# A change to a kernel

A Trainium2 kernel in Tile for eight cores. Each change is traced through the code before it is run; then its result is given, and at the end why.

## The inputs

From the reference program:

~~~python
D_MODEL = 1024
BATCH = 1
SEQ = 256
DEPTH = 2
CHUNK = 64
HEAD_DIM = 64
EPS = 1e-6
ATTN_HEADS = 8
ATTN_WIDTH = ATTN_HEADS * HEAD_DIM
LEFT_CHUNKS = 8
BAND_CHUNKS = LEFT_CHUNKS + 1
BAND_LEN = BAND_CHUNKS * CHUNK
MAX_REL = 128
REL_TABLE = MAX_REL + CHUNK
SSM_WIDTH = D_MODEL // 4
SSM_GROUP = 16
SSM_GROUPS = SSM_WIDTH // SSM_GROUP
SSM_STATE = 64
DT_MIN = 1e-3
DT_MAX = 1e-1
RET_HEADS = 4
RET_WIDTH = RET_HEADS * HEAD_DIM
ROPE_BASE = 10000.0
MIX_WIDTH = ATTN_WIDTH + SSM_WIDTH + RET_WIDTH
IN_WIDTH = 3 * ATTN_WIDTH + SSM_WIDTH + 4 * RET_WIDTH
N_GROUPS = 4
EXPERTS_PER_GROUP = 8
N_EXPERTS = N_GROUPS * EXPERTS_PER_GROUP
TOP_K = 2
EXPERT_FF = 256
kernel_name = "hybrid_streaming_encoder_hmoe"
~~~

The reference program's inputs, by name, type and shape, before any split over the cores:

~~~text
x: bfloat16 [1, 256, 1024]
c: bfloat16 [1, 1024]
norm1_g: bfloat16 [2, 1024]
norm2_g: bfloat16 [2, 1024]
w_ada: bfloat16 [2, 1024, 6144]
b_ada: bfloat16 [2, 6144]
w_in: bfloat16 [2, 1024, 2816]
attn_rel_bias: bfloat16 [2, 8, 192]
ssm_a_re: bfloat16 [2, 16, 64]
ssm_a_im: bfloat16 [2, 16, 64]
ssm_log_dt: bfloat16 [2, 16]
ssm_b_re: bfloat16 [2, 16, 64, 16]
ssm_b_im: bfloat16 [2, 16, 64, 16]
ssm_c_re: bfloat16 [2, 16, 16, 64]
ssm_c_im: bfloat16 [2, 16, 16, 64]
ssm_d: bfloat16 [2, 256]
ssm_w_glu: bfloat16 [2, 256, 256]
ssm_b_glu: bfloat16 [2, 256]
ret_gn_g: bfloat16 [2, 256]
w_out: bfloat16 [2, 1024, 1024]
moe_w_group: bfloat16 [2, 1024, 4]
moe_b_group: bfloat16 [2, 4]
moe_w_expert: bfloat16 [2, 1024, 32]
moe_b_expert: bfloat16 [2, 32]
moe_w_gate: bfloat16 [2, 32, 1024, 256]
moe_w_up: bfloat16 [2, 32, 1024, 256]
moe_w_down: bfloat16 [2, 32, 256, 1024]
final_g: bfloat16 [1024]
~~~

## The kernel

This version passes the check below. Parts that the changes do not touch are left out, as marked.

~~~python
import math
import numpy as np
import ml_dtypes
import concourse.bass as bass
from concourse import mybir
BF = mybir.dt.bfloat16
F32 = mybir.dt.float32
I32 = mybir.dt.int32
E = mybir.EngineType
A = mybir.ActivationFunctionType
O = mybir.AluOpType
X = mybir.AxisListType.X
RG = [list(range(8))]
CORES = ("core_a", "core_b", "hbm")
EPS = 1e-6
MAGIC = 12582912.0
C1 = 6.28125
C2 = 2.0 * math.pi - C1
TWO_PI = 6.2831845
CAP = 64
def input_shard_spec():
    return {
# ... lines 23 to 51 left out
    lg = np.log1p(-np.exp2(-5.0 - np.arange(4)))
# ... lines 53 to 60 left out
def kernel(tc, ins, outs):
# ... lines 62 to 66 left out
    scr = nc.dram_tensor("rb_scratch", [2, 512], BF)
    pid = nc.sync.partition_id()
    V, S, G, PE, SP = nc.vector, nc.scalar, nc.gpsimd, nc.tensor, nc.sync
    sync = mybir.DependencyInfo(mybir.DependencyClass.Sync, mybir.DependencyReason.DATA)
    def tt(o, a, b, op, e=None):
        return (e or V).tensor_tensor(out=o, in0=a, in1=b, op=op)
    def ts(o, a, s1, op0, s2=None, op1=None, e=None):
        kw = {} if op1 is None else dict(op1=op1)
        return (e or V).tensor_scalar(out=o, in0=a, scalar1=s1, scalar2=s2, op0=op0, **kw)
    def stt(o, a, s, b, op0, op1):
        return V.scalar_tensor_tensor(out=o, in0=a, scalar=s, in1=b, op0=op0, op1=op1)
    with (
# ... lines 79 to 82 left out
    ):
        def ps(dt=F32, name="ps"):
            return pm.tile([128, 512 if dt == F32 else 1024], dt, name=name, tag="ps")
        modp = [kp.tile([128, 8, n], F32, name=f"modp{i}") for i, n in enumerate((16, 32, 16, 32))]
        yts = [kp.tile([128, 2, 32], BF, name=f"yts{l}") for l in range(2)]
        h2k = [[kp.tile([128, 2, 512], BF, name=f"h2k{l}{j}") for j in range(2)] for l in range(2)]
        msk = [kp.tile([128, 2, 4], BF, name=f"msk{l}") for l in range(2)]
        cwk = [kp.tile([128, 2, 4], BF, name=f"cwk{l}") for l in range(2)]
        mrv = [[kp.tile([128, 8, 64], BF, name=f"mrv{l}{j}") for j in range(4)] for l in range(2)]
        prv = [[kp.tile([128, 8, 64], BF, name=f"prv{l}{j}") for j in range(4)] for l in range(2)]
        hT1 = [[kp.tile([128, 4, 256], BF, name=f"hT1_{l}{j}") for j in range(2)] for l in range(2)]
        fin = [kp.tile([128, 2, 256], BF, name=f"fin{j}") for j in range(4)]
        wrt = kp.tile([128, 8, 2, 36], BF, name="wrt")
        shared = [wrt[:]] + [t[:] for t in modp + yts + sum(prv, []) + sum(h2k, []) + msk + cwk + sum(mrv, []) + hT1[0] + hT1[1] + fin]
        with tc.collective(replica_groups=RG, shared_outs=shared, sems=len(shared)) as cc:
            nsem = [0]
            def xchg(dst, src, **kw):
                sem = cc.sems[nsem[0]]
                nsem[0] += 1
                inc = cc.remote_dma_broadcast_einops(dst, src, remote_sem=sem, **kw)
                cc.wait_inc(sem, inc, acquire=[dst])
            paced = []
            WINDOW = 6
            def pload(o, i):
                d = SP.dma_start(out=o, in_=i)
                if len(paced) >= WINDOW:
                    tc.add_manual_dep(d.ins, paced[-WINDOW].ins.name, sync, reason="pace")
                paced.append(d)
                return d
            ccol = kp.tile([128, 1], BF, name="ccol")
            SP.dma_start(out=ccol[:], in_=ins["c"][:, :].rearrange("o p -> p o"))
            wada = kp.tile([128, 6144], BF, name="wada", tag="wada")
            SP.dma_start(out=wada[:, 0:2048], in_=ins["w_ada"][0, :, 0:2048])
            xown = kp.tile([32, 1024], BF, name="xown")
            cst = kp.tile([128, 768], BF, name="cst")
            SP.dma_start(out=cst[:, 0:256], in_=cst_d[:, 0:256])
            SP.dma_start(out=xown[:], in_=ins["x"][0, bass.ds(pid * 32, 32), :])
            rb = kp.tile([2, 192], BF, name="rb")
            bgl = kp.tile([1, 2, 256], BF, name="bgl")
            are = kp.tile([128, 2], BF, name="are")
            aim = kp.tile([128, 2], BF, name="aim")
            ldt = kp.tile([128, 2], BF, name="ldt")
# ... lines 125 to 129 left out
            dmy = kp.tile([128, 4], F32, name="dmy")
            epst = kp.tile([128, 1], F32, name="epst")
            V.memset(dmy[:], 0.0)
            econ = kp.tile([128, 2], F32, name="econ")
            G.memset(econ[:], math.e)
            V.memset(epst[:], EPS)
            nhalf = kp.tile([128, 2], F32, name="nhalf")
            V.memset(nhalf[:], -0.5)
            onesrow = kp.tile([1, 32], BF, name="onesrow")
            V.memset(onesrow[:], 1.0)
            bbs = [kp.tile([128, 2, 128], BF, name=f"bb{l}") for l in range(2)]
            for l in range(2):
                V.memset(bbs[l][:], 0.0)
            cb = kp.tile([32, 2, 2, 128], BF, name="cb")
# ... lines 144 to 146 left out
            perm = kp.tile([128, 128], BF, name="perm")[:]
            anti = kp.tile([128, 128], BF, name="anti")[:]
            masked = kp.tile([1, 128], BF, name="masked")
            V.memset(masked[:], 0.0)
            V.memset(masked[:, 0:64], -30000.0)
            row64 = kp.tile([1, 64], BF, name="row64")
            V.memset(row64[:], 1.0)
            trow = kp.tile([128, 256], BF, name="trow")[:]
            slot = kp.tile([128, 4 * CAP], BF, name="slot")[:]
            full = kp.tile([128, 128], BF, name="full")[:]
            tri = kp.tile([128, 128], BF, name="tri")[:]
            G.iota(trow, pattern=[[1, 256]], base=0, channel_multiplier=0, allow_small_or_imprecise_dtypes=True)
            win = [kp.tile([128, 8, 448], BF, name="win", tag="win")]
# ... lines 160 to 176 left out
            rowsA = kp.tile([96, 128], BF, name="rowsA")
            SP.dma_start(out=rowsA[:], in_=ins["b_ada"][:, :].rearrange("l (j p) -> (l j) p", p=128))
            rowsB = kp.tile([40, 128], BF, name="rowsB")
# ... lines 180 to 183 left out
            rbx = kp.tile([2, 512], BF, name="rbx")
            hk = [kp.tile([128, 384], BF, name=f"hk{l}") for l in range(2)]
            br = kp.tile([128, 2, 2, 16], BF, name="br")
            dd = kp.tile([32, 2], BF, name="dd")
            dec = kp.tile([128, 384], BF, name="dec")
            wrs = kp.tile([128, 2, 36], BF, name="wrs")
            gng = kp.tile([128, 2, 32], BF, name="gng")
            gnh = kp.tile([128, 2, 32], F32, name="gnh")
            mod = kp.tile([128, 96], F32, name="mod")
            bada = kp.tile([128, 96], F32, name="bada")
            gvec = kp.tile([128, 40], F32, name="gvec")
            scal = kp.tile([128, 4, 8], F32, name="scal")
            cond = kp.tile([128, 1], BF, name="cond")
            small = lambda nm: kp.tile([128, 2], F32, name=nm)
            mark = {}
            fills = []
            def fill():
                if fills:
                    next(fills[0], None)
            def mod_send(i, w, c0, n, split=None, e=None):
                p = ps(name="pmod")
                def mm(a, b):
                    for j in range(a, b):
                        PE.matmul(p[:, j:j + 1], lhsT=w[:, (c0 % 48 + j) * 128:(c0 % 48 + j + 1) * 128],
                                  rhs=cond[:], start=True, stop=True)
                mm(0, split or n)
                m = kp.tile([128, n], F32, name=f"mods{i}")
                def go():
                    if split:
                        mm(split, n)
                    last = S.copy(out=m[:], in_=p[:, 0:n]) if e is S else V.tensor_copy(m[:], p[:, 0:n])
                    xchg(modp[i][:], m[:], repeat="R p f -> S p R f")
                    return last
                return go
            def mod_recv(i, c0, n):
                V.tensor_reduce(out=mod[:, c0:c0 + n], in_=modp[i][:].rearrange("p r j -> p j r"), axis=X, op=O.add)
                fill()
                tt(mod[:, c0:c0 + n], mod[:, c0:c0 + n], bada[:, c0:c0 + n], O.add)
                fill()
            def make_scale(l, which):
                sc = mod[:, l * 48 + which * 24 + 8: l * 48 + which * 24 + 16]
                stt(scal[:, l * 2 + which, :], sc, 1.0, gvec[:, which * 16 + l * 8: which * 16 + l * 8 + 8], O.add, O.mult)
                fill()
                return scal[:, l * 2 + which, :], mod[:, l * 48 + which * 24: l * 48 + which * 24 + 8]
            def warm(n):
                pw = ps(name="pw")
                for i in range(n):
                    PE.matmul(pw[:, 0:256], lhsT=ident, rhs=cst[:, 0:256], start=(i == 0), stop=(i == n - 1))
            def norm(xT, scale_shift, outs_bf, nwarm=0, r_first=False, reload=A.Exp, pre=None):
                sq = wk.tile([128, 8, 32], BF, name="nsq")
# ... lines 234 to 242 left out
                m = wk.tile([128, 32], F32, name="nms")
                S.activation(out=m[:], in_=p[:, 0:32], func=A.Sqrt, bias=epst[:])
                xs = wk.tile([128, 8, 32], F32, name="nxs")
                r = wk.tile([128, 32], F32, name="nrs")
# ... lines 247 to 264 left out
                xr = [wk.tile([128, 4, 32], F32, name=f"nxr{j}") for j in range(2)]
# ... lines 266 to 276 left out
            def send_h1(l, xT, reload=A.Exp, pre=None):
                def ss():
                    if l == 0:
                        mod_recv(0, 0, 16)
                    else:
                        return sc1
                    return make_scale(l, 0)
                h1b = [kp.tile([128, 4, 32], BF, name=f"h1b{l}{j}") for j in range(2)]
                last = norm(xT, ss, [t[:] for t in h1b], nwarm=(24 if l == 0 else 10), r_first=(l == 0), reload=reload, pre=pre)
                for j in range(2):
                    xchg(hT1[l][j][:], h1b[j][:], repeat="R p k t -> S p k (R t)")
                return last
            cosT, ssA, ssB = [], [], []
            def ssm_tables(l, inter=iter(())):
                for _ in ssm_tables2(l, inter):
                    pass
                return tabfin[0]
            tabfin = []
            def ssm_tables2(l, inter=iter(())):
                c2 = kp.tile([128, 512], BF, name=f"cosT{l}")
                s2 = kp.tile([128, 512], BF, name=f"sinA{l}")
                s3 = kp.tile([128, 512], BF, name=f"sinB{l}")
                jobs = [(c2[:, 0:256], 0.25), (s2[:, 0:256], 0.0)]
                fs = [wk.tile([128, 256], F32, name=f"scf256{i}", tag=f"scf256{i}") for i in range(2)]
                ks = [wk.tile([128, 256], F32, name=f"sck256{i}", tag=f"sck256{i}") for i in range(2)]
# ... lines 302 to 315 left out
                def fin():
                    G.tensor_copy(c2[:, 256:512], c2[:, 0:256])
                    ts(s2[:, 256:512], s2[:, 0:256], -1.0, O.mult, e=G)
                    G.tensor_copy(s3[:, 0:256], s2[:, 0:256])
                    G.tensor_copy(s3[:, 256:512], s2[:, 0:256])
                tabfin.append(fin)
            def ssm_weights(l):
                bb = bbs[l]
                t1 = wk.tile([128, 2, 16], F32, name="bt1")
                t2 = wk.tile([128, 2, 16], F32, name="bt2")
                ts(t1[:], br[:, l], wr[:, l:l + 1], O.mult)
                ts(t2[:], br[:, l], wi[:, l:l + 1], O.mult)
                for g in range(2):
                    q = slice(g * 64, (g + 1) * 64)
                    o = bb[q].rearrange("p j (c f) -> p j c f", c=4)[:, :, :, g * 16:(g + 1) * 16]
                    four = lambda x: x.unsqueeze(1).to_broadcast([64, 4, 16])
                    tt(o[:, 0], four(t1[q, 0, :]), four(t2[q, 1, :]), O.subtract)
                    tt(o[:, 1], four(t1[q, 1, :]), four(t2[q, 0, :]), O.add)
            def ssm_weights_t(l):
                bb = bbs[l]
                p = ps(BF)
                bT = kp.tile([128, 256], BF, name=f"bT{l}")
# ... lines 338 to 341 left out
                cT = kp.tile([128, 3, 32], BF, name=f"cT{l}")
# ... lines 343 to 348 left out
            def ssm_skip(l):
                p = ps()
                PE.matmul(p[:, 0:32], lhsT=rep4[:], rhs=dgo[l][:], start=True, stop=True)
                dg = kp.tile([128, 32], BF, name=f"dg{l}")
                return dg, lambda: V.tensor_copy(dg[:], p[:, 0:32])
            def attn_bias(l):
                p = ps()
                PE.matmul(p[:, 0:256], lhsT=anti, rhs=hk[l][:, 128:384], start=True, stop=False)
                PE.matmul(p[:, 256:512], lhsT=anti, rhs=hk[l][:, 0:256], start=False, stop=False)
                for c in (64, 448):
                    PE.matmul(p[:, c:c + 64], lhsT=masked[:], rhs=row64[:], start=False, stop=(c == 448))
                b = kp.tile([128, 512], BF, name=f"bias{l}")
                if l == 0:
                    S.copy(out=b[:], in_=p[:])
                else:
                    V.tensor_copy(b[:], p[:])
                return b
            S.activation(out=dmy[0:1, 0:1], in_=dmy[0:1, 1:2], func=A.Tanh)
            th = kp.tile([128, 1], F32, name="cth")
            S.activation(out=th[:], in_=ccol[:], func=A.Tanh, scale=0.5)
            cf = kp.tile([128, 1], F32, name="cf")
# ... lines 370 to 381 left out
            def behind(x):
                def ld(o, i):
                    d = SP.dma_start(out=o, in_=i)
                    tc.add_manual_dep(d.ins, x.ins.name, sync, reason="behind the exchange")
                return ld
            load_win(0, behind(last), range(2, 5))
            SP.dma_start(out=wada[:, 2048:3072], in_=ins["w_ada"][0, :, 2048:3072])
            xT = kp.tile([128, 8, 32], F32, name="xT0")
# ... lines 390 to 393 left out
            def rows_in():
                pT = ps(BF)
                PE.transpose(pT[:, 0:96], rowsA[:], ident[0:96, 0:96])
                PE.transpose(pT[:, 96:136], rowsB[:], ident[0:40, 0:40])
                mark["pT"] = pT
# ... lines 399 to 441 left out
            def load_rbb():
                G.dma_start(out=rbb[:, :, 0:4], in_=ins["moe_b_group"][:, :].unsqueeze(0))
                G.dma_start(out=rbb[:, :, 4:36], in_=ins["moe_b_expert"][:, :].unsqueeze(0))
# ... lines 445 to 480 left out
            rbb = kp.tile([1, 2, 36], BF, name="rbb")
            def load_wada(l, c0, n, after=None):
                for c in range(c0, c0 + n, 1024):
                    d = pload(wada[:, c:c + 1024], ins["w_ada"][l, :, c:c + 1024])
                    if after is not None:
                        tc.add_manual_dep(d.ins, after.ins.name, sync, reason="behind the exchange")
            def load_mid(l, hook=None):
                wr = kp.tile([96, 1024], BF, name="wor", tag="wor")
                wo = kp.tile([128, 2, 1024], BF, name="wo", tag="wo")
                wg = kp.tile([128, 2, 256], BF, name="wglu", tag="wglu")
                pload(wr[0:64, :], ins["w_out"][l, bass.ds(pid * 64, 64), :])
                pload(wr[64:96, :], ins["w_out"][l, bass.ds(pid * 32 + 768, 32), :])
                if hook is not None:
                    hook()
                pload(wg[:], ins["ssm_w_glu"][l].rearrange("(q h) f -> q h f", h=2))
                for h in range(2):
                    pload(wo[:, h, :], ins["w_out"][l, 512:768].rearrange("(q h) f -> q h f", h=2)[:, h, :])
                return wr, wo, wg
            mguA = kp.tile([128, 4, 8, 2, 256], BF, name="mgu")
            mdA = kp.tile([128, 4, 2, 1024], BF, name="md")
# ... lines 501 to 518 left out
            rep4 = kp.tile([32, 128], BF, name="rep4")
            dgo = [kp.tile([32, 32], BF, name=f"dgo{l}") for l in range(2)]
            def pool_tables(part):
                if part == 1:
                    G.affine_select(out=tri, in_=full, pattern=[[1, 128]], compare_op=O.is_ge, fill=0.0, base=0, channel_multiplier=-1)
                    G.iota(slot, pattern=[[0, 4], [1, CAP]], base=1, channel_multiplier=0, allow_small_or_imprecise_dtypes=True)
                    return
                G.tensor_copy(rep4[:].rearrange("p (c m) -> p c m", c=4), ident[0:32, 0:32].unsqueeze(1).to_broadcast([32, 4, 32]))
                for l in range(2):
                    ts(dgo[l][:], ident[0:32, 0:32], dd[:, l:l + 1], O.mult, e=G)
# ... lines 529 to 532 left out
            def mixers(l, hT, w, send):
                def rhs(k):
                    return hT[k // 4][:, k % 4, :]
# ... lines 536 to 538 left out
                def proj(p_, n, c, k0):
                    for k in range(k0, k0 + 4):
                        PE.matmul(p_[0:n, 0:256], lhsT=w[:, k, c:c + n], rhs=rhs(k), start=(k == 0), stop=(k == 7))
                proj(prq, 128, 128, 0)
                def proj_u(k0):
                    for k in range(k0, k0 + 4):
                        PE.matmul(pu[(k % 4) * 32:(k % 4 + 1) * 32, 0:256], lhsT=w[:, k, 416:448], rhs=rhs(k),
                                  start=(k < 4), stop=(k >= 4))
                proj_u(0)
                proj(prq, 128, 128, 4)
                rq = wk.tile([128, 256], BF, name="rq")
# ... lines 550 to 554 left out
                u_ = wk.tile([128, 256], BF, name="u_")
# ... lines 556 to 565 left out
                r0 = wk.tile([128, 256], BF, name="r0")
                r1 = wk.tile([128, 256], BF, name="r1")
                tt(r0[:], rq[:], ct, O.mult)
                tt(r1[:], psw[:, 0:256], st, O.mult)
                q_ = wk.tile([64, 256], BF, name="q_")
                k_ = wk.tile([64, 256], BF, name="k_")
                b_ = wk.tile([128, 512], BF, name="b_", tag="b_")
# ... lines 573 to 578 left out
                qr = wk.tile([64, 256], BF, name="qr")
                kr = wk.tile([64, 256], BF, name="kr")
# ... lines 581 to 583 left out
                z0 = wk.tile([128, 512], BF, name="z0", tag="z0")
                z1 = wk.tile([128, 512], BF, name="z1", tag="z1")
                z = wk.tile([128, 512], BF, name="z", tag="z")
                x0 = wk.tile([128, 512], BF, name="x0", tag="x0")
                x1 = wk.tile([128, 512], BF, name="x1", tag="x1")
# ... lines 589 to 593 left out
                def token_major(i):
                    for k in range(8):
                        PE.matmul(ptm[:, i * 256:i * 256 + 160], lhsT=rhs(k)[:, i * 128:(i + 1) * 128],
                                  rhs=w[:, k, 256:416], start=(k == 0), stop=(k == 7))
# ... lines 598 to 606 left out
                innf = wk.tile([128, 384], F32, name="innf")
# ... lines 608 to 620 left out
                def scan(j):
                    c = slice(j * 256, (j + 1) * 256)
                    V.tensor_tensor_scan(out=z[:, c], data0=rr[:, l:l + 1].to_broadcast([128, 256]),
                                         data1=pz[:, c], initial=0.0, op0=O.mult, op1=O.add)
                inn = wk.tile([128, 384], BF, name="inn")
                tt(inn[:], innf[:], dec[:], O.mult, e=G)
                mx = wk.tile([128, 2], F32, name="mx")
                V.reduce_max(out=mx[:, 0:1], in_=pssc[:, 0:128], axis=X, negate=True)
                V.reduce_max(out=mx[:, 1:2], in_=pssc[:, 256:512], axis=X, negate=True)
                P_ = wk.tile([128, 384], BF, name="P_")
                sm = wk.tile([128, 2], F32, name="sm")
# ... lines 632 to 634 left out
                dgs = wk.tile([128, 2, 128], BF, name="dgs")
                V.reciprocal(out=sm[:], in_=sm[:])
                scan(1)
                vv = wk.tile([128, 2, 160], BF, name="vv")
                S.copy(out=vv[:], in_=ptm3[:, :, 0:160])
                gt = wk.tile([128, 2, 32], F32, name="gt")
# ... lines 641 to 645 left out
                gg = wk.tile([128, 2, 32], F32, name="gg")
# ... lines 647 to 651 left out
                mv = wk.tile([128, 2, 2], F32, name="mv")
                st6 = [wk.tile([128, 6], F32, name=f"st6{i}") for i in range(2)]
                vr = wk.tile([128, 2], F32, name="vr")
                rs = wk.tile([128, 2], F32, name="rs")
# ... lines 656 to 670 left out
                PT = wk.tile([128, 384], BF, name="PT")
                V.tensor_copy(PT[:], ppt[:, 0:384])
                warm(2)
                (msend if l == 0 else msend3)()
                if l == 0:
                    xchg(wrt[:], wrs[:], repeat="R p l f -> S p R l f")
                    pool_tables(1)
                    load_rbb()
                yr = wk.tile([128, 2, 32], F32, name="yr")
                for i in range(2):
                    stt(yr[:, i, :], pyr[:, i * 64:i * 64 + 32], mv[:, i, 0:1], gt[:, i, :], O.subtract, O.mult)
                yg = wk.tile([128, 2, 32], BF, name="yg")
                tt(yg[:], yr[:], rs[:].unsqueeze(2).to_broadcast([128, 2, 32]), O.mult)
                warm(3)
                pya = ps(name="pya")
                PE.matmul(pya[0:64, 0:256], lhsT=vv[:, 0, 0:64], rhs=PT[:, 0:256], start=True, stop=False)
                PE.matmul(pya[0:64, 128:256], lhsT=vv[:, 1, 0:64], rhs=PT[:, 256:384], start=False, stop=True)
                warm(2)
                pyt = ps(BF, name="pyt")
                for i in range(2):
                    PE.transpose(pyt[64:96, i * 128:(i + 1) * 128], yg[:, i, :], ident)
                warm(1)
                ycat = wk.tile([96, 256], BF, name="ycat")
                S.copy(out=ycat[0:64, :], in_=pya[0:64, 0:256])
# ... lines 695 to 699 left out
                py = ps(name="py")
# ... lines 701 to 705 left out
                ysT = wk.tile([32, 256], BF, name="ysT")
# ... lines 707 to 709 left out
            yb = kp.tile([128, 8, 32], BF, name="yb")
            for l in range(2):
                def send(src):
                    xchg(yts[l][:], src[:], rearrange="R (p h) (S t) -> S (R p) h t", sizes=dict(p=16, t=32, h=2))
                ycat = mixers(l, hT1[l], win[l], send)
                wor, wo, wglu = mid
                for j in range(4):
# ... lines 717 to 721 left out
                    psrc = wk.tile([128, 2, 8, 32], BF, name="psrc", tag=f"psrc{j}")
                    mark["ys"] = (V.tensor_copy if j % 2 == 0 else S.copy)(out=psrc[:].rearrange("p k s t -> p (k s t)"), in_=pa[:])
                    xchg(prv[l][j][:].rearrange("p r (k t) -> p r k t", k=2), psrc[:], rearrange="R p k S t -> S p R k t")
                for c in chunks[16:28]:
                    d = pload(*c)
                    tc.add_manual_dep(d.ins, mark["ys"].ins.name, sync, reason="behind the exchange")
                shh = wk.tile([128, 8], BF, name="shh")
                shl = wk.tile([128, 8], BF, name="shl")
                s_, sh_ = scal[:, l * 2 + 1, :], mod[:, l * 48 + 24: l * 48 + 32]
                def mod_mid():
                    mod_recv(1 + 2 * l, 16 + 48 * l, 32)
                    make_scale(l, 1)
                    V.tensor_copy(shh[:], sh_)
                    tt(shl[:], sh_, shh[:], O.subtract)
# ... lines 736 to 741 left out
                ysh = wk.tile([128, 2, 32], F32, name="ysh")
                ts(ysh[:], ys[:], 0.5, O.mult)
                for m in range(2):
                    for g in range(2):
                        PE.matmul(pg[:, m * 32:(m + 1) * 32], lhsT=wglu[:, g, m::2], rhs=ys[:, g, :],
                                  start=False, stop=(m == 1 and g == 1))
                def psum_in(j, r0=0):
                    for r in range(r0, 8):
                        PE.matmul(po[j // 2][:, (j % 2) * 64:(j % 2 + 1) * 64], lhsT=ident, rhs=prv[l][j][:, r, :],
                                  start=(j % 2 == 0 and r == 0), stop=(j == 3 and r == 7))
                sg = wk.tile([128, 64], F32, name="sg")
                S.activation(out=sg[:], in_=pg[:, 0:64], func=A.Tanh, scale=0.5)
                ys2 = wk.tile([128, 2, 32], BF, name="ys2")
                stt(ys2[:], sg[:].rearrange("p (a b) -> p a b", a=2), 1.0, ysh[:], O.add, O.mult)
                S.activation(out=dmy[0:1, 0:1], in_=sg[0:1, 0:1], func=A.Sqrt, scale=0.0)
                psum_in(0)
                psum_in(1)
# ... lines 759 to 772 left out
                pcs = wk.tile([32, 36], F32, name="pcs")
                xT1 = kp.tile([128, 8, 32], F32, name=f"x1T{l}")
                qs = [slice(4 * j, 4 * j + 4) for j in range(2)]
                for j in range(2):
                    g1 = mod[:, l * 48 + 16 + 4 * j: l * 48 + 20 + 4 * j].unsqueeze(2).to_broadcast([128, 4, 32])
                    tt(xT1[:, qs[j]], po[j][:, 0:128].rearrange("p (k t) -> p k t", k=4), g1, O.mult)
                    tt(xT1[:, qs[j]], xT1[:, qs[j]], xT[:, qs[j]], O.add)
                sq = wk.tile([128, 8, 32], BF, name="nsq")
                pn = ps(name="pn")
                pt = ps(name="pt")
                for j in range(2):
# ... lines 784 to 786 left out
                    for k in range(4 * j, 4 * j + 4):
                        PE.matmul(pn[:, 0:32], lhsT=ones, rhs=sq[:, k, :], start=(k == 0), stop=(k == 7))
                S.copy(out=pcs[:], in_=pc[0:32, 0:36])
                xs = wk.tile([128, 8, 32], F32, name="nxs")
                xh = wk.tile([128, 8, 32], BF, name="xh")
                xl = wk.tile([128, 8, 32], BF, name="xl")
# ... lines 793 to 798 left out
                m = wk.tile([128, 33], F32, name="nmr")
                S.activation(out=m[0:32, 32:33], in_=pt[0:32, 0:1], func=A.Sqrt, bias=epst[0:32, :])
                S.activation(out=m[:, 0:32], in_=pn[:, 0:32], func=A.Sqrt, bias=epst[:])
                r = wk.tile([32, 1], F32, name="nrr")
                V.reciprocal(out=r[:], in_=m[0:32, 32:33])
                S.activation(out=dmy[0:1, 1:2], in_=m[0:1, 0:1], func=A.Exp, scale=0.0)
                pr = ps(name="pr")
                for k in range(8):
                    PE.matmul(pr[0:32, 0:36], lhsT=xh[:, k, :], rhs=wrt[:, k, l, :], start=(k == 0), stop=False)
                for k in range(8):
                    PE.matmul(pr[0:32, 0:36], lhsT=xl[:, k, :], rhs=wrt[:, k, l, :], start=False, stop=(k == 7))
                warm(4)
                h2b = kp.tile([128, 8, 32], BF, name=f"h2b{l}")
                xr = [wk.tile([128, 4, 32], F32, name=f"nxr{j}") for j in range(2)]
# ... lines 813 to 816 left out
                tt(h2b[:, qs[0]], xr[0][:], xs[:, qs[0]], O.add)
                tt(h2b[:, qs[1]], xr[1][:], xs[:, qs[1]], O.add, e=G)
                lg = wk.tile([32, 36], F32, name="lg")
                stt(lg[:], pr[0:32, 0:36], r[:], pcs[:], O.mult, O.add)
                gm = wk.tile([32, 8], F32, name="gm")
                V.reduce_max(out=gm[:, 0:1], in_=lg[:, 0:4], axis=X)
                mk = wk.tile([32, 4], F32, name="mk")
                ts(mk[:], lg[:, 0:4], gm[:, 0:1], O.is_ge, -1.0, O.add)
                em = wk.tile([32, 4, 8], F32, name="em")
                stt(em[:], mk[:].unsqueeze(2).to_broadcast([32, 4, 8]), 1e30,
                    lg[:, 4:36].rearrange("p (g e) -> p g e", g=4), O.mult, O.add)
                em2 = em[:].rearrange("p g e -> p (g e)")
                ts(gm[:, 1:2], gm[:, 0:1], -1.0, O.mult)
                m8 = wk.tile([32, 8], F32, name="m8")
# ... lines 831 to 834 left out
                h2t = [wk.tile([32, 512], BF, name=f"h2t{j}") for j in range(2)]
                mks = kp.tile([32, 32], BF, name=f"mks{l}")
                ts(mks[:], em2, m8[:, 1:2], O.is_ge)
                xchg(msk[l][:], mks[:], rearrange="R (h p) (S e) -> S (R p) h e", sizes=dict(p=16, e=4))
                ts(gm[:, 4:5], m8[:, 0:1], -1.0, O.mult)
                warm(7)
                ge = wk.tile([32, 4], F32, name="ge")
                ee = wk.tile([32, 32], F32, name="ee")
                last = S.activation(out=h2t[0][:], in_=pk[0][0:32, 0:512], func=A.Copy, scale=r[:])
                xchg(h2k[l][0][:], h2t[0][:], repeat="R (h p) f -> S (R p) h f", sizes=dict(p=16))
                ts(h2t[1][:], pk[1][0:32, 0:512], r[:], O.mult)
                xchg(h2k[l][1][:], h2t[1][:], repeat="R (h p) f -> S (R p) h f", sizes=dict(p=16))
                S.activation(out=ge[:], in_=lg[:, 0:4], func=A.Exp, bias=gm[:, 1:2], accum_out=gm[:, 2:3])
                S.activation(out=ee[:], in_=em2, func=A.Exp, bias=gm[:, 4:5])
                S.activation(out=dmy[0:1, 2:3], in_=ee[0:1, 0:1], func=A.Silu, scale=0.0)
                for c in chunks[28:]:
                    d = pload(*c)
                    tc.add_manual_dep(d.ins, last.ins.name, sync, reason="behind the exchange")
                if l == 0:
                    wada = kp.tile([128, 6144], BF, name="wada", tag="wada")
                    win.append(kp.tile([128, 8, 448], BF, name="win", tag="win"))
# ... lines 856 to 863 left out
                warm(6)
                sl = wk.tile([128, 8], F32, name="sl")
                oh = wk.tile([128, 2, 4, CAP], BF, name="oh")
                def one_hot(h):
                    tt(oh[:, h], slot.rearrange("p (e c) -> p e c", e=4),
                       sl[:, h * 4:h * 4 + 4].unsqueeze(2).to_broadcast([128, 4, CAP]), O.is_equal)
# ... lines 870 to 872 left out
                cw = wk.tile([32, 32], F32, name="cw")
                stt(cw[:], em2, m8[:, 1:2], ee[:], O.is_ge, O.mult)
                V.reduce_sum(out=gm[:, 3:4], in_=cw[:], axis=X)
                tt(gm[:, 3:4], gm[:, 3:4], gm[:, 2:3], O.mult)
                ov = wk.tile([128, 1], F32, name="ov")
                V.reduce_max(out=ov[:], in_=pp[:, 8:12], axis=X)
                V.reciprocal(out=gm[:, 3:4], in_=gm[:, 3:4])
                ovi = wk.tile([128, 1], I32, name="ovi")
                ts(ovi[:], ov[:], float(CAP) + 0.5, O.is_gt)
                cwb = kp.tile([32, 32], BF, name=f"cwb{l}")
                ts(cwb[:], cw[:], gm[:, 3:4], O.mult)
                xchg(cwk[l][:], cwb[:], rearrange="R (h p) (S e) -> S (R p) h e", sizes=dict(p=16, e=4))
                pgt = [ps(name=f"pgt{j}") for j in range(4)]
# ... lines 886 to 892 left out
                hc = [wk.tile([128, 2, 256], BF, name=f"hc{j}", tag=("b_", "z0", "z1", "z")[j]) for j in range(4)]
                for j in range(4):
                    o, i_ = hc[j][:].rearrange("p a b -> p (a b)"), pgt[j][:]
                    if j % 2 == 1:
                        V.tensor_copy(o, i_)
                    else:
                        S.copy(out=o, in_=i_)
                flag = nc.values_load(ovi[0:1, 0:1], engines=[E.PE, E.DVE, E.Activation, E.SP, E.Pool],
                                      min_val=0, max_val=1, skip_runtime_bounds_check_because="a comparison gives 0 or 1")
                woh = wk.tile([128, 2, 4, CAP], BF, name="woh")
                ohT = wk.tile([128, 2, 256], BF, name="ohT")
                def scatter_matrix():
                    for h in range(2):
                        tt(woh[:, h], oh[:, h], cwk[l][:, h, :].unsqueeze(2).to_broadcast([128, 4, CAP]), O.mult, e=G)
                    pot = ps(BF, name="pot")
                    for a in range(2):
                        for h in range(2):
                            PE.transpose(pot[:, (a * 2 + h) * 128:(a * 2 + h + 1) * 128],
                                         woh[:, h, 2 * a:2 * a + 2, :].rearrange("p e c -> p (e c)"), ident)
                    for a in range(2):
                        S.copy(out=ohT[:, a, :].rearrange("p (s h q) -> p h s q", s=8, h=2),
                               in_=pot[:, a * 256:(a + 1) * 256].rearrange("p (h s q) -> p h s q", h=2, s=8))
                def gate_up(e, between=None):
                    gu = moew[e][0]
                    pgu = ps(name="pgu")
                    for k in range(8):
                        if k == 4 and between is not None:
                            between()
                        for q in range(2):
                            for ft in range(2):
                                PE.matmul(pgu[:, q * 128 + ft * CAP:q * 128 + (ft + 1) * CAP],
                                          lhsT=gu[:, k, q, ft * 128:(ft + 1) * 128],
                                          rhs=hc[k // 2][:, k % 2, e * CAP:(e + 1) * CAP],
                                          start=(k == 0 and q == 0 and ft == 0), stop=(k == 7 and q == 1 and ft == 1))
                    a0 = wk.tile([128, 128], F32, name="a0", bufs=2)
                    S.activation(out=a0[:], in_=pgu[:, 0:128], func=A.Silu)
                    a1 = wk.tile([128, 2, CAP], BF, name="a1", bufs=3)
                    tt(a1[:].rearrange("p a b -> p (a b)"), a0[:], pgu[:, 128:256], O.mult)
                    return a1
                def down(a, pair, py2):
                    for n in range(2):
                        for i in range(2):
                            for ft in range(2):
                                PE.matmul(py2[n][i * CAP:(i + 1) * CAP, :], lhsT=pair[i][:, ft, :],
                                          rhs=moew[2 * a + i][1][:, ft, n * 512:(n + 1) * 512],
                                          start=(ft == 0), stop=(ft == 1))
                def y_evac(py2, a):
                    y_ = [wk.tile([128, 512], BF, name=f"yy{a}{n}", tag=("x0", "x1", "scf2560", "sck2560")[a * 2 + n]) for n in range(2)]
                    V.tensor_copy(y_[0][:], py2[0][:])
                    S.copy(out=y_[1][:], in_=py2[1][:])
                    return y_
                def scatter(y_, a, acc):
                    for m in range(8):
                        PE.matmul(acc[m // 2][:, (m % 2) * 256:(m % 2 + 1) * 256],
                                  lhsT=y_[m // 4][:, (m % 4) * 128:(m % 4 + 1) * 128], rhs=ohT[:, a, :],
                                  start=(a == 0 and m % 2 == 0), stop=(a == 1 and m % 2 == 1))
                hTf = kp.tile([128, 8, 2, 128], BF, name="hTf")
                def overflow(acc):
                    ovw = wk.tile([128, 2, 4], F32, name="ovw")
                    ts(ovw[:].rearrange("p h e -> p (h e)"), sl[:], float(CAP) + 0.5, O.is_gt)
                    tt(ovw[:], ovw[:], cwk[l][:], O.mult)
                    for a in range(2):
                        pz = ps(BF, name="pz")
                        for k in range(4):
                            for h in range(2):
                                PE.transpose(pz[:, (k * 2 + h) * 128:(k * 2 + h + 1) * 128],
                                             h2k[l][a][:, h, k * 128:(k + 1) * 128], ident)
                        V.tensor_copy(hTf[:, 4 * a:4 * a + 4].rearrange("p k h q -> p (k h q)"), pz[:])
                    with tc.For_i(0, 4, 1) as e:
                        one = bass.ds(e, 1)
                        aT = wk.tile([128, 2, 8, 2, 16], BF, name="aT")
                        for h in range(2):
                            pgu = ps(name="pgu")
                            for k in range(8):
                                PE.matmul(pgu[:], lhsT=hTf[:, k, h, :], rhs=mguA[:, one, k].rearrange("p o a f -> p (o a f)"),
                                          start=(k == 0), stop=(k == 7))
                            o0 = wk.tile([128, 256], F32, name="o0")
                            o1 = wk.tile([128, 256], BF, name="o1")
                            S.activation(out=o0[:], in_=pgu[:, 0:256], func=A.Silu)
                            stt(o1[:], o0[:], ovw[:, h, one], pgu[:, 256:512], O.mult, O.mult)
                            pz = ps(BF, name="pz")
                            for ft in range(2):
                                PE.transpose(pz[:, ft * 128:(ft + 1) * 128], o1[:, ft * 128:(ft + 1) * 128], ident)
                            V.tensor_copy(aT[:, :, :, h, :], pz[:, 0:256].rearrange("p (f s q) -> p f s q", f=2, s=8))
                        for ft in range(2):
                            for m in range(8):
                                PE.matmul(acc[m // 2][:, (m % 2) * 256:(m % 2 + 1) * 256],
                                          lhsT=mdA[:, one, ft, m * 128:(m + 1) * 128].rearrange("p o f -> p (o f)"),
                                          rhs=aT[:, ft].rearrange("p s h q -> p (s h q)"), start=False, stop=False)
# ... lines 982 to 986 left out
                if l == 0:
                    for _ in tab1:
                        break
                a_2 = gate_up(2)
                down(0, (a_0, a_1), py2)
                y0 = y_evac(py2, 0)
                scatter_matrix()
                acc = []
                def scatter0():
                    acc.extend(ps(name=f"acc{j}") for j in range(4))
                    scatter(y0, 0, acc)
                if l == 0:
                    for _ in tab1:
                        pass
                    ssm_weights(1)
                a_3 = gate_up(3)
                scatter0()
                with tc.If(flag > 0):
                    overflow(acc)
                py3 = [ps(name=f"py3{n}") for n in range(2)]
                down(1, (a_2, a_3), py3)
                y1 = y_evac(py3, 1)
                scatter(y1, 1, acc)
                if l == 0:
                    go = mod_send(2, wada, 48, 16)
                g2o = l * 48 + 40
                xT2 = kp.tile([128, 8, 32], F32, name=f"x2T{l}")
                for j in range(4):
                    msrc = wk.tile([128, 2, 8, 32], BF, name=f"msrc{j}", tag=f"msrc{j % 2}", bufs=2)
                    src = acc[j][:].rearrange("p (k s t) -> p k s t", k=2, s=8)
                    if j % 2 == 0:
                        last = tt(msrc[:], src, mod[:, g2o + 2 * j:g2o + 2 * j + 2].unsqueeze(2).unsqueeze(3).to_broadcast([128, 2, 8, 32]), O.mult)
                    else:
                        for k in range(2):
                            m = 2 * j + k
                            if m == 7:
                                last = ts(msrc[:, k], src[:, k], mod[:, g2o + m:g2o + m + 1], O.mult)
                            else:
                                S.activation(out=msrc[:, k], in_=src[:, k], func=A.Copy, scale=mod[:, g2o + m:g2o + m + 1])
                    xchg(mrv[l][j][:].rearrange("p r (k t) -> p r k t", k=2), msrc[:], rearrange="R p k S t -> S p R k t")
                if l == 0:
                    go()
                    tabfin[1]()
                    def pl2(o, i):
                        d = pload(o, i)
                        tc.add_manual_dep(d.ins, last.ins.name, sync, reason="behind the exchange")
                    pl2(hk[1][:], hks[1])
                    load_wada(1, 2048, 4096)
                if l == 0:
                    ssmw.append(ssm_weights_t(1))
                warm(6)
                S.activation(out=dmy[0:1, 2:3], in_=msrc[0:1, 1, 0, 0:1], func=A.Sqrt, scale=0.0)
                sqf = wk.tile([128, 8, 32], BF, name="nsq") if l == 1 else None
                for j in range(2):
                    pz = ps(name="pz")
                    for i in range(2):
                        for r in range(8):
                            PE.matmul(pz[:, i * 64:(i + 1) * 64], lhsT=ident, rhs=mrv[l][2 * j + i][:, r, :],
                                      start=(i == 0 and r == 0), stop=(i == 1 and r == 7))
                    tt(xT2[:, 4 * j:4 * j + 4, :], pz[:, 0:128].rearrange("p (k t) -> p k t", k=4), xT1[:, 4 * j:4 * j + 4, :], O.add)
                    if l == 1:
                        q = slice(4 * j, 4 * j + 4)
# ... lines 1049 to 1054 left out
                if l == 0:
                    last = send_h1(1, xT)
                    load_win(1, pl2, range(5, 9))
                    bias.append(attn_bias(1))
                    skips.append(ssm_skip(1))
                    skips[1][1]()
                    warm(6)
                    mid = load_mid(1)
                    moew, chunks = moe_chunks(1)
# ... lines 1064 to 1067 left out
            def ytr_(j):
                for k in range(4):
                    PE.transpose(pys[j][0:32, k * 128:(k + 1) * 128], yb[:, 4 * j + k, :], ident)
# ... lines 1071 to 1074 left out
            rf = wk.tile([32, 2], F32, name="rf")
            S.activation(out=rf[:, 0:1], in_=pn[0:32, 0:1], func=A.Sqrt, bias=epst[0:32, :])
            V.reciprocal(out=rf[:, 1:2], in_=rf[:, 0:1])
            yo = [kp.tile([32, 256], BF, name=f"yo{j}") for j in range(4)]
            for j in (0, 2, 1, 3):
                src = pys[j // 2][0:32, (j % 2) * 256:(j % 2 + 1) * 256]
                if j < 2:
                    ts(yo[j][:], src, rf[:, 1:2], O.mult)
                else:
                    S.activation(out=yo[j][:], in_=src, func=A.Copy, scale=rf[:, 1:2])
            for j in (0, 2, 1, 3):
                xchg(fin[j][:], yo[j][:], repeat="R (p h) f -> S (R p) h f", sizes=dict(p=16))
                (SP if j < 2 else S).dma_start(out=out[0].rearrange("(q h) f -> q h f", h=2)[:, :, 256 * j:256 * j + 256], in_=fin[j][:])
~~~

## The check

Each version is built for the chip and then run in the instruction-level simulator with its race detector on. The run must end, and the outputs must be finite and agree with the reference within bounds. A version can fail by a data race, a semaphore race, a deadlock, NaN or inf, wrong values, a read of memory that it has not written, or a refusal by the build. The simulator fills memory that was never written with NaN and refuses most reads of bytes that still belong to an earlier tile. Tile gives a tile its slot at its first write; tiles of one tag take their slots in the order in which the code first writes them, while other ready work may be reordered; a deadlock over slots is found when the kernel is built. The race detector takes semaphore waits and drains, with what follows from them, as order. Queue order serves between TensorE's matmuls and transposes, except in the row-tile case below; on another engine it does not order a compute instruction's write after an earlier compute instruction's read, whatever the distance. It also counts as data races, when nothing orders them, two engines on one PSUM bank and 32-partition quadrant, reads included; two matmuls from different row tiles of one tiling mode into one bank and quadrant; and two Pool instructions in which different Q7 cores both read or both write the same 16 partitions, the cores being counted from each operand's start partition. A wait on an engine's compute instruction covers its earlier compute instructions. Most reads of SBUF or PSUM bytes last written under another tensor's name are refused, padding included.

## Change 1, to the kernel above

~~~diff
--- before.py
+++ after.py
@@ -807,17 +807,17 @@
                     PE.matmul(pr[0:32, 0:36], lhsT=xh[:, k, :], rhs=wrt[:, k, l, :], start=(k == 0), stop=False)
                 for k in range(8):
                     PE.matmul(pr[0:32, 0:36], lhsT=xl[:, k, :], rhs=wrt[:, k, l, :], start=False, stop=(k == 7))
-                warm(4)
+                warm(2)
                 h2b = kp.tile([128, 8, 32], BF, name=f"h2b{l}")
                 xr = [wk.tile([128, 4, 32], F32, name=f"nxr{j}") for j in range(2)]
                 mb = m[:, 0:32].unsqueeze(1).to_broadcast([128, 4, 32])
                 shb = [sh_[:, q].unsqueeze(2).to_broadcast([128, 4, 32]) for q in qs]
                 tt(xr[0][:], shb[0], mb, O.mult)
                 tt(xr[1][:], shb[1], mb, O.mult, e=G)
+                lg = wk.tile([32, 36], F32, name="lg")
+                stt(lg[:], pr[0:32, 0:36], r[:], pcs[:], O.mult, O.add)
                 tt(h2b[:, qs[0]], xr[0][:], xs[:, qs[0]], O.add)
                 tt(h2b[:, qs[1]], xr[1][:], xs[:, qs[1]], O.add, e=G)
-                lg = wk.tile([32, 36], F32, name="lg")
-                stt(lg[:], pr[0:32, 0:36], r[:], pcs[:], O.mult, O.add)
                 gm = wk.tile([32, 8], F32, name="gm")
                 V.reduce_max(out=gm[:, 0:1], in_=lg[:, 0:4], axis=X)
                 mk = wk.tile([32, 4], F32, name="mk")
@@ -826,7 +826,6 @@
                 stt(em[:], mk[:].unsqueeze(2).to_broadcast([32, 4, 8]), 1e30,
                     lg[:, 4:36].rearrange("p (g e) -> p g e", g=4), O.mult, O.add)
                 em2 = em[:].rearrange("p g e -> p (g e)")
-                ts(gm[:, 1:2], gm[:, 0:1], -1.0, O.mult)
                 m8 = wk.tile([32, 8], F32, name="m8")
                 V.max(out=m8[:], in_=em2)
                 pk = [ps(BF, name=f"pk{j}") for j in range(2)]
@@ -836,6 +835,7 @@
                 mks = kp.tile([32, 32], BF, name=f"mks{l}")
                 ts(mks[:], em2, m8[:, 1:2], O.is_ge)
                 xchg(msk[l][:], mks[:], rearrange="R (h p) (S e) -> S (R p) h e", sizes=dict(p=16, e=4))
+                ts(gm[:, 1:2], gm[:, 0:1], -1.0, O.mult)
                 ts(gm[:, 4:5], m8[:, 0:1], -1.0, O.mult)
                 warm(7)
                 ge = wk.tile([32, 4], F32, name="ge")
@@ -861,7 +861,7 @@
                 PE.matmul(pp[:, 4:8], lhsT=full, rhs=msk[l][:, 0, :], start=False, stop=False)
                 PE.matmul(pp[:, 8:12], lhsT=full, rhs=msk[l][:, 0, :], start=False, stop=False)
                 PE.matmul(pp[:, 8:12], lhsT=full, rhs=msk[l][:, 1, :], start=False, stop=True)
-                warm(6)
+                warm(4)
                 sl = wk.tile([128, 8], F32, name="sl")
                 oh = wk.tile([128, 2, 4, CAP], BF, name="oh")
                 def one_hot(h):
@@ -1001,10 +1001,10 @@
                     ssm_weights(1)
                 a_3 = gate_up(3)
                 scatter0()
+                py3 = [ps(name=f"py3{n}") for n in range(2)]
+                down(1, (a_2, a_3), py3)
                 with tc.If(flag > 0):
                     overflow(acc)
-                py3 = [ps(name=f"py3{n}") for n in range(2)]
-                down(1, (a_2, a_3), py3)
                 y1 = y_evac(py3, 1)
                 scatter(y1, 1, acc)
                 if l == 0:
@@ -1019,10 +1019,7 @@
                     else:
                         for k in range(2):
                             m = 2 * j + k
-                            if m == 7:
-                                last = ts(msrc[:, k], src[:, k], mod[:, g2o + m:g2o + m + 1], O.mult)
-                            else:
-                                S.activation(out=msrc[:, k], in_=src[:, k], func=A.Copy, scale=mod[:, g2o + m:g2o + m + 1])
+                            last = S.activation(out=msrc[:, k], in_=src[:, k], func=A.Copy, scale=mod[:, g2o + m:g2o + m + 1])
                     xchg(mrv[l][j][:].rearrange("p r (k t) -> p r k t", k=2), msrc[:], rearrange="R p k S t -> S p R k t")
                 if l == 0:
                     go()
~~~

### Trace

1. The hunks, in order.
 - Router: `warm(4)` becomes `warm(2)` (tile `pw`, tag "ps"). `lg` and its `stt` move ahead of the two `h2b` adds.
 - `gm[:, 1:2]` negation moves from before `V.max` to after the `msk` exchange.
 - Slot section: `warm(6)` becomes `warm(4)`, beside `pp`.
 - Experts: `py3` (two "ps" banks) and `down(1, ...)` move ahead of the `tc.If`.
 - Evacuation: m == 7 moves from VectorE `ts` to a ScalarE activation; `last` is now set at every odd-j activation.

2. Warm counts. `warm(2)` issues i=0 with start=True and i=1 with stop=True; `warm(4)` issues i=0..3, start on the first and stop on the last. Each writes only its own `pw` bank, which nobody reads, and the operands `ident` and `cst` are unchanged. One tile per call remains, so the slot sequence is the same. Closed.

3. Does the earlier `lg` read something not yet written? It reads `pr[0:32, 0:36]`, `r[:]` and `pcs[:]`. `pr` is closed by `stop=(k == 7)` of the `xl` loop, `r` by `V.reciprocal(out=r[:], ...)`, `pcs` by `S.copy(out=pcs[:], in_=pc[0:32, 0:36])`. All stand above the new place. Only `pr` is in PSUM, so the one-PSUM-tensor-input rule of VectorE holds. Tile tracks the dependencies across engines. The Pool add for `h2b[:, qs[1]]` keeps its order after the Pool multiply for `xr[1]`. Closed.

4. Who reads `gm[:, 1:2]`? The `ge` activation uses `bias=gm[:, 1:2]`, which comes after the new place. The printed reads between, `m8[:, 1:2]` among them, are of other tiles. Part of 831 to 834 is left out; the diff context shows `V.max` and `pk` there. The source `gm[:, 0:1]` is not rewritten. Exchange calls keep their order, so `cc.sems[nsem[0]]` gives the same semaphores.

5. Is there a PSUM slot deadlock with `py3` live across the `If`? Pool size is in lines 79 to 82, left out. PSUM has 8 banks per partition, one per tile. At the `If` these are live: `acc0..3` (4), written by `scatter0()`, and `py3[0..1]` (2), read only by `y_evac(py3, 1)` afterwards. That is 6, a set already live together before the change. `py2` was freed by `y_evac(py2, 0)`, `pot` by the `ohT` copies, and `pgu` of `gate_up(3)` by its Silu and multiply.

6. `overflow` by hand with two free banks, X and Y. a=0: `pz` in X, transposed, read by `V.tensor_copy`. a=1: `pz` in Y, likewise. Loop h=0: `pgu` in X, read by Silu and `stt` into `o0`, `o1`; `pz` in Y, read into `aT`. h=1: `pgu` in X once those reads end, `pz` in Y. Trips e=0, 1, 3 are alike. No more than two are needed at once, and each is released by a reader inside the body, none by `y_evac`. Would a strict ring instead point at `acc0`? Old order: acc×4, pz, pz, pgu, pz fill eight, and the second `pgu` would have needed `acc0`, live until after; a strict ring would not have built, so slots come from a free pool. With eight slots this closes; the exact count is unseen.

7. Does moving `down(1)` disturb accumulation? It reads `a_2`, `a_3` and `moew`, all written before. It writes `py3` banks with start on ft == 0, for partitions 0–63 and 64–127, separate quadrants. The Trainium skill states the clearing is per bank and written quadrants, so `acc` bits survive. Overflow adds to `acc` with start=False and scatter a=1 follows. The `acc` sums keep their order. `y_evac` stays after the `If`, and its tags are not used in `overflow`.

8. ScalarE m == 7: `src[:, 1]` is [128, 8, 32] in `acc[3]`, output bf16 SBUF, scale a [128,1] fp32 column, the form used for m = 2, 3, 6. Bank `acc[3]` now has one reader engine. `xchg` and the dummy Sqrt on `msrc[0:1, 1, 0, 0:1]` depend through Tile.

9. `last`: j=1 sets ScalarE, j=2 VectorE, j=3, k=1 ScalarE. `pl2` takes `last.ins` of an issued instruction; no cycle arises, since that activation waits on `acc[3]` and `mod` only. `send_h1` rebinds it later, as in the old text.

10. Weighing: no step leaves a fault. The riskiest new access is `py3` held across `overflow`, closed by `V.tensor_copy(aT[:, :, :, h, :], ...)` and the `stt` into `o1`, which free the two working banks. The forecast is a pass, with the unseen slot count as the remaining doubt.

Verdict before the run: it passes the check (chance of passing: 85 in 100).

### Result

The version deadlocked.

~~~text
concourse.bass_interp.DeadlockException: Deadlock detected!
Tile pz_1277 (needed by I-1273, BassTileConditionalBlock from kernel.py::1006) is waiting for a slot of tag 'ps' of pool 'mm' (bufs=8); only 6 of that tag's slots are held (by acc0_1251, acc1_1252, acc2_1253, acc3_1254, py30_1263, py31_1264), but this control-flow block can't start until as many are free as its body uses.
If the tiles on a line above must be live at the same time, raise bufs= for their tag or give some of them another tag.
Core 0, ins I-1362, InstTensorCopy from kernel.py::941 deadlocked waiting for instruction I-1273, BassTileConditionalBlock from kernel.py::1006 to start in instruction I-1362
Core 0, ins I-1363, InstTensorCopy from kernel.py::942 deadlocked waiting for instruction I-1273, BassTileConditionalBlock from kernel.py::1006 to start in instruction I-1363
Core 0, ins I-1364, InstMatmult from kernel.py::946 deadlocked waiting for instruction I-1362, InstTensorCopy from kernel.py::941 to complete in instruction I-1364
Core 0, ins I-1364, InstMatmult from kernel.py::946 deadlocked waiting for instruction I-1352, InstMatmult from kernel.py::979 to start in instruction I-1364
Core 0, ins I-1364, InstMatmult from kernel.py::946 deadlocked waiting for instruction I-1273, BassTileConditionalBlock from kernel.py::1006 to start in instruction I-1364
Core 0, ins I-1364, InstMatmult from kernel.py::946 deadlocked waiting for instruction I-1353, InstMatmult from kernel.py::979 to start in instruction I-1364
Core 0, ins I-1365, InstMatmult from kernel.py::946 deadlocked waiting for instruction I-1362, InstTensorCopy from kernel.py::941 to complete in instruction I-1365
Core 0, ins I-1365, InstMatmult from kernel.py::946 deadlocked waiting for instruction I-1364, InstMatmult from kernel.py::946 to start in instruction I-1365
Core 0, ins I-1366, InstMatmult from kernel.py::946 deadlocked waiti
~~~

## Trying a fix

The message says that the `ps` tag has 8 slots and that six are held, by `acc0` to `acc3`, `py30` and `py31`. The block I-1273 needs `pz_1277` but cannot start until as many slots are free as its body uses. Two free slots do not suffice; the version before the change left 8 - 4 = 4. The hunk that moved `py3` and `down(1, ...)` above `tc.If` took the other two. Their only readers, I-1362 and I-1363 at lines 941 and 942, are the copies of `y_evac(py3, 1)`, which stand behind the block and wait for it to start, which closes the cycle. The message is cut after I-1365. A repair can release both banks before the block. Evacuating there keeps the early `down(1)`; the final scatter stays behind the block.

~~~diff
--- before.py
+++ after.py
@@ -1004,7 +1004,7 @@
                 py3 = [ps(name=f"py3{n}") for n in range(2)]
                 down(1, (a_2, a_3), py3)
+                y1 = y_evac(py3, 1)
                 with tc.If(flag > 0):
                     overflow(acc)
-                y1 = y_evac(py3, 1)
                 scatter(y1, 1, acc)
                 if l == 0:
~~~

The two copies now release `py30` and `py31` before the block, so only the four `acc` banks remain held and four slots are free, as before the change. The new risk is `y1` living across the block in tags `scf2560` and `sck2560`; the printed body of `overflow` uses neither, and `tab1` is drained earlier. The scatter with the closing stop still follows. A second fault in the other hunks is possible but none is visible. Chance of passing: 93 in 100.

The patched version passed the check.

The run confirms that the block builds and the check passes once both `py3` banks are evacuated before it; it was not run on a chip. It shows that the body needs at most four slots, not whether three or four. The patch cures the fault for the check. It keeps the early `down(1, ...)`. Moving that back below the block is another place, at the cost of that hunk.

## Why change 1 failed

The deciding rule comes from the message: this control-flow block cannot start until as many slots are free as its body uses. The earlier order met it because `py3` was first written after the block, which therefore began with only the `acc` tiles of the tag held. The same body of `overflow` built there with at most four slots free and did not build here with two, so it needs three or four.

On a chip. The build stops while the instructions are being ordered, so no program exists and nothing reaches a chip.

The trace in hindsight. Step 6 went wrong. It says "No more than two are needed at once, and each is released by a reader inside the body", and "With eight slots this closes". A hand order of the body can manage with two slots, and even with one, because each `pgu` or `pz` is read for the last time before the next one must be written. The body as built uses more than two, although its six tiles in at most four slots do share some. It was never checked whether the block must have its whole requirement free before it starts.

The printed code gave the warning: six `ps` tiles are traced in `overflow`, four of them in the `For_i` body, against two free slots.

Step 5's count of six held tiles is right, but its "a set already live together before the change" was no comfort. Earlier, `acc` and `py3` lived together only after the block.

Step 10 named the right place, `py3` held across `overflow`, then closed it with readers inside the body. Those readers cannot run before the block starts. The run shows no second fault in the other hunks.

To carry over. When a change makes tiles live across a `tc.If` whose body does not use them, subtract their slots of the tag and compare the rest with the slots that the whole body uses, nested `For_i` included. Readers inside the body cannot supply slots that the block needs before it may start.
